# A change to a kernel

A Trainium2 kernel in raw Bass. Each change is traced through the code before it is run; then its result is given, and at the end why.

## The inputs

From the reference program:

~~~python
D_MODEL = 1024
BATCH = 1
SEQ = 256
DEPTH = 1
HEAD_DIM = 64
MIX_WIDTH = D_MODEL
A_WIDTH = D_MODEL // 4
A_HEADS = A_WIDTH // HEAD_DIM
A_DK = HEAD_DIM
A_DV = HEAD_DIM
B_WIDTH = D_MODEL // 2
B_BLOCKS = B_WIDTH // HEAD_DIM
B_CONV = 4
LRU_C = 8.0
C_WIDTH = MIX_WIDTH - A_WIDTH - B_WIDTH
C_HEADS = C_WIDTH // HEAD_DIM
C_DV = HEAD_DIM
C_DK = C_DV // 2
C_GATE_RANK = 16
C_GATE_NORM = 16.0
CHUNK = 64
D_FF = 2688
FFN_CONV = 3
EPS = 1e-6
F_FLOOR = 1e-20
IN_SIZES = (A_HEADS * A_DK, A_HEADS * A_DK, A_HEADS * A_DV, A_HEADS * A_DV,
            B_WIDTH, B_WIDTH,
            C_HEADS * C_DK, C_HEADS * C_DK, C_WIDTH, C_WIDTH, C_GATE_RANK)
IN_SPLITS = tuple(int(s) for s in np.cumsum(IN_SIZES)[:-1])
IN_COLS = int(sum(IN_SIZES))
DEPTH_2 = 2
BLK = 128
GRID_W = 64
WIN_HEADS = 4
WIN_KV_HEADS = 2
WINDOW = 128
MLA_HEADS = 4
MLA_Q_RANK = 256
MLA_KV_RANK = 128
MLA_NOPE = 64
MLA_ROPE = 32
MLA_V = 64
AX_HEADS = 4
AX_KV_HEADS = 2
DIFF_HEADS = 4
DIFF_QK = 32
def setup_inputs(seed=0):
    out = dict(first_inputs(seed))
    for name, value in second_inputs(seed + 1).items():
        if name != "x":
            out[name + "_2"] = value
    return out
def setup_inputs(seed=0):
    import zlib
    import numpy as np
    out = dict(_drawn_inputs(seed))
    spreads = {}
    factors = {'hgrn_norm': 3.765,
     'rg_b_a': 8.0,
     'rg_b_x': 4.866,
     'gla_b_gate': 4.128,
     'gla_norm': 3.719,
     'win_sink_2': 8.0,
     'mla_q_norm_2': 8.0,
     'mla_kv_norm_2': 8.0,
     'ax_q_norm_2': 8.0,
     'ax_k_norm_2': 8.0,
     'diff_subln_2': 8.0}
    for name, (base, spread) in spreads.items():
        noise = np.random.default_rng([zlib.crc32(name.encode()), seed]).standard_normal(out[name].shape)
        drawn = base * np.exp(spread * noise) if base else spread * noise
        out[name] = jnp.asarray(drawn.astype(out[name].dtype))
    for name, factor in factors.items():
        out[name] = (out[name] * factor).astype(out[name].dtype)
    return out
~~~

## The kernel

This version passes the check below. Parts that the changes do not touch are left out, as marked.

~~~python
from contextlib import ExitStack
import numpy as np
import concourse.bass as bass
from concourse import mybir
from concourse.alu_op_type import AluOpType as ALU
F32 = mybir.dt.float32
BF16 = mybir.dt.bfloat16
I32 = mybir.dt.int32
F32R = mybir.dt.float32r
ACT = mybir.ActivationFunctionType
X = mybir.AxisListType.X
P = 128
S = 256
M = S // P
D = 1024
KD = D // P
HALF = 512
HD = 64
A_Q, A_F, A_I, A_G, B_X, B_G, C_Q, C_K, C_V, C_G, C_LR = 0, 256, 512, 768, 1024, 1536, 2048, 2176, 2304, 2560, 2816
IN1 = 2832
LR_RANK = 16
# ... lines 22 to 44 left out
WCOLS = 256
# ... lines 46 to 51 left out
FFN_TILES = [FT1] + [FT2] * (2 * LAYERS)
BY_TOKENS = 2
# ... lines 54 to 60 stand in the diff
for _l in range(LAYERS):
    CHUNKS += [("ffn", 1 + 2 * _l, j) for j in range(FT2)]
    CHUNKS += [("in2", _l, j) for j in range(len(IN2_CHUNKS))] + [("out2", _l, j) for j in range(4)]
    CHUNKS += [("ffn", 2 + 2 * _l, j) for j in range(FT2)]
CHUNK_NO = {c: i for i, c in enumerate(CHUNKS)}
# ... lines 66 to 109 left out
class Signal:
    def __init__(self, sem):
        self.sem, self.n, self.at, self.counted = sem, 0, {}, False
    def one(self, event=None, by=1):
        self.n += by
        self.at[event] = self.n
        return by
    def dma(self, event=None):
        return self.one(event, 16)
# ... lines 119 to 123 left out
def program(nc, A, C, out):
    ctx = ExitStack()
    with ctx:
        def sb(name, shape, dt=F32):
            return ctx.enter_context(nc.sbuf_tensor(name, shape, dt))
        bank = [ctx.enter_context(nc.psum_tensor(f"bank{i}", [P, HALF], F32)) for i in range(8)]
        signals = []
        def signal(name):
            signals.append(Signal(ctx.enter_context(nc.semaphore(name))))
            return signals[-1]
# ... lines 134 to 137 left out
        bias_loaded = signal("biases_loaded")
        norm_rows_loaded, gains_loaded = signal("norm_rows_loaded"), signal("layer_gains_loaded")
# ... lines 140 to 145 stand in the diff
        gate_done, up_done, down_done, sum_done = (signal(n) for n in ("gate_done", "up_done", "down_done", "ffn_sum_done"))
        gate_side, gate_summed, up_side = signal("gate_side_copied"), signal("gate_summed"), signal("up_side_copied")
# ... lines 148 to 157 left out
        t_copied_v, t_copied_a = signal("features_copied_vector"), signal("features_copied_scalar")
        tok_copied_a = signal("tokens_copied_scalar")
# ... lines 160 to 183 left out
        hi_gu = [sb(f"hi_gu{i}", [P, KD * WCOLS], F32R) for i in range(2)]
        lo_gu = [sb(f"lo_gu{i}", [P, KD * WCOLS], F32R) for i in range(2)]
        st_dn = [sb(f"st_dn{i}", [P, D]) for i in range(2)]
# ... lines 187 to 189 left out
        xTh, xTl = xT[:, :, 0, :], xT[:, :, 1, :]
# ... lines 191 to 198 left out
        hi_dn = [over(f"hi_dn{i}", D, (at_down, at_proj)[i // 2] + 4 * D * (i % 2)) for i in range(RING)]
        lo_dn = [over(f"lo_dn{i}", D, (at_down, at_proj)[i // 2] + 4 * (KD * WCOLS + D * (i % 2))) for i in range(RING)]
# ... lines 201 to 261 left out
        lr, wup = c(S), c(P)
# ... lines 263 to 267 left out
        wab = [t_[:, :, :].rearrange("p a b -> p (a b)").rearrange("p (b j) -> p b j", b=4) for t_ in (nonlin, act32)]
# ... lines 269 to 297 left out
        SCALE_A, SCALE_B, SCALE_C, SCALE_D = HD ** -0.5, (NOPE + ROPE) ** -0.5, HD ** -0.5, 32 ** -0.5
        gv, at = {}, 0
# ... lines 300 to 305 stand in the diff
        mq = n[:, :, 0:384].rearrange("p m (h d) -> p m h d", d=96)
        mkk = n[:, :, 384:768].rearrange("p m (h d) -> p m h d", d=96)
# ... lines 308 to 330 left out
        def high_of(c):
            return (hi_out2 if third_place(c) else hi_out3) if outside_ring(c) else hi_gu[c % 2]
        def low_of(c):
# ... lines 334 to 341 stand in the diff
        def cols_view(t_, c):
            return t_[:, :].rearrange("p (k n) -> p k n", k=KD)[:, :, 0:width_of(c)]
        def pair_view(t_, c):
            return t_[:, :].rearrange("p (w k n) -> p w k n", w=2, k=KD)
        def split_view(t_, c):
            return t_[:, :] if width_of(c) == WCOLS else cols_view(t_, c)
        def split_views(tensors, c):
            kind, _, j = CHUNKS[c]
            heads = {2: 2, 6: 4, 7: 4}.get(j) if kind == "in2" else None
            if heads is None:
                return [tuple(split_view(t_, c) for t_ in tensors)]
            staged = tensors[0][:, :].rearrange("p (k a b d) -> p b k a d", k=KD, a=heads, b=2)
            kept = [t_[:, :].rearrange("p (k b a d) -> p b k a d", k=KD, a=heads, b=2) for t_ in tensors[1:]]
            return [(staged[:, b], *(t_[:, b] for t_ in kept)) for b in range(2)]
        def cols_source(c, c0, width):
            kind, st, j = CHUNKS[c]
            w = {"t": A["w_in"][0], "tok": A["w_in"][0], "out": A["w_out"][0], "in2": A["w_in_2"][st], "out2": A["w_out_2"][st]}[kind]
            return w[:, c0:c0 + width].rearrange("(k p) n -> p k n", p=P)
        def pieces_of(c):
# ... lines 361 to 363 left out
            return [({"t": (T_ORDER * 2)[j], "tok": TOK_ORDER[j % 4], "out": j * WCOLS, "out2": j * WCOLS}[kind], width_of(c))]
        def pair_source(c, w):
            _, f, j = CHUNKS[c]
            if f == 0:
                m = (A["ffn_w_gate"], A["ffn_w_val"])[w][0][:, j * P:(j + 1) * P]
            else:
                m = A["ffn_w_gu_2"][(f - 1) // 2, (f - 1) % 2][:, w * DFF2 + j * P:w * DFF2 + (j + 1) * P]
            return m.rearrange("(k p) n -> p k n", p=P)
        def down_source(g):
            f = max(i for i in range(len(FFN_FIRST)) if FFN_FIRST[i] <= g)
            m = A["ffn_w_down"][0] if f == 0 else A["ffn_w_down_2"][(f - 1) // 2, (f - 1) % 2]
# ... lines 375 to 380 left out
        def wait_low(eng, c):
            s = wt_low_p if c in low_by_pool else wt_low_v
            eng.wait_ge(s.sem, s[c])
# ... lines 384 to 394 left out
        def wait_used(eng, c):
            kind, st, j = CHUNKS[c]
            if kind == "ffn":
                eng.wait_ge(up_done.sem, up_done[tile_no(st, j)])
            elif kind == "t" or kind == "in2" and j in FEATURES2:
                eng.wait_ge(t_done.sem, t_done[c, 1 if width_of(c) == WCOLS else 0])
            else:
                eng.wait_ge(tok_done.sem, tok_done[c, 1])
# ... lines 403 to 417 left out
        def wait_summed(eng, i, m, h):
# ... lines 419 to 421 left out
            else:
                eng.wait_ge(tok_done.sem, tok_done[CHUNK_NO[kind, st, 2 * h + 1], m])
        def sync_program(sp):
            def load_cols(c):
                if c >= 2:
                    wait_low(sp, c - 2)
                at, ld = 0, wt_loaded[c % 2]
                for c0, width in pieces_of(c):
                    sp.dma_start(cols_view(st_gu[c % 2], c)[:, :, at:at + width], cols_source(c, c0, width)).then_inc(
                        ld.sem, ld.dma(c if at + width == width_of(c) else None))
                    at += width
            def load_pair(c):
                wait_low(sp, c - 2)
                ld = wt_loaded[c % 2]
                sp.dma_start(pair_view(st_gu[c % 2], c)[:, 0], pair_source(c, 0)).then_inc(ld.sem, ld.dma())
                sp.dma_start(pair_view(st_gu[c % 2], c)[:, 1], pair_source(c, 1)).then_inc(ld.sem, ld.dma(c))
            def load_down(g):
                if g >= 2:
                    sp.wait_ge(dn_low.sem, dn_low[g - 2])
                ld = dn_loaded[g % 2]
                sp.dma_start(st_dn[g % 2][:, :], down_source(g)).then_inc(ld.sem, ld.dma(g))
            def ffn_first_loads(f):
                for j in range(2):
                    load_pair(CHUNK_NO["ffn", f, j])
                if f in (2, 4):
                    sp.wait_ge(up_proj.sem, up_proj[(f - 2) // 2, 1, 1])
                for j in range(2):
                    load_down(tile_no(f, j))
            def norm_rows(i):
                sp.wait_ge(normed_v.sem, normed_v[i - 1, 1, 1])
                if i == 2:
                    sp.dma_start(gb[:, 0, :], all_partitions(A["norm_final"], D)).then_inc(norm_rows_loaded.sem, norm_rows_loaded.dma(i))
                else:
                    for w, name in enumerate(("ln_g_2", "ln_b_2")):
                        sp.dma_start(gb[:, w, :], all_partitions(A[name][(i - 3) // 3, (i - 3) % 3], D)).then_inc(
                            norm_rows_loaded.sem, norm_rows_loaded.dma(i))
            def ffn_loads(f):
                for j0 in range(2, FFN_TILES[f], 2):
# ... lines 460 to 462 left out
                    if f == 0 and j0 == 8:
                        sp.dma_start(staged_distances, C["distances"]).then_inc(bias_loaded.sem, bias_loaded.dma())
                    if f == 0 and j0 == 12:
                        sp.dma_start(staged_slopes, C["slopes"]).then_inc(bias_loaded.sem, bias_loaded.dma())
                    if f == 0 and j0 == 16:
                        sp.dma_start(rope, C["rope"].rearrange("p m a b -> p m (a b)")).then_inc(bias_loaded.sem, bias_loaded.dma("all"))
                        layer_vectors(0)
                    for j in here:
                        load_pair(CHUNK_NO["ffn", f, j])
                    for j in here:
                        load_down(tile_no(f, j))
            def layer_vectors(l):
                for at, name, block in ((0, "mla_q_norm_2", 0), (1, "mla_q_norm_2", 1), (2, "mla_kv_norm_2", 0)):
                    sp.dma_start(lat_gain[:, at:at + 1], A[name][l, block * P:(block + 1) * P].rearrange("(p a) -> p a", a=1)).then_inc(
                        gains_loaded.sem, gains_loaded.dma())
                for name in ("ax_q_norm_2", "ax_k_norm_2", "diff_subln_2", "win_sink_2"):
                    sp.dma_start(gv[name], all_partitions(A[name][l], gv[name].shape[1])).then_inc(gains_loaded.sem, gains_loaded.dma())
                sp.dma_start(gv["lam"], all_partitions(A["diff_lambda_2"][l].rearrange("a b -> (a b)"), 128)).then_inc(gains_loaded.sem, gains_loaded.dma())
                sp.dma_start(gv["init"], all_partitions(C["lam_init"][l], 2)).then_inc(gains_loaded.sem, gains_loaded.dma(l))
            for m in range(M):
                sp.dma_start(x[:, m, :], A["x"][0, m * P:(m + 1) * P, :]).then_inc(x_loaded[m].sem, x_loaded[m].dma(0))
            sp.dma_start(ident[:, :], C["ident"]).then_inc(ident_loaded.sem, ident_loaded.dma(0))
            load_cols(0)
            for name, count in PARS[1:]:
                v = A[name]
                v = v if len(v.shape) == 1 else (v.rearrange("a n -> (a n)") if len(v.shape) == 2 else v.rearrange("a b n -> (a b n)"))
                sp.dma_start(rows[PAR_AT[name]:PAR_AT[name] + count, :], v.rearrange("(a n) -> a n", n=P)).then_inc(rows_loaded.sem, rows_loaded.dma())
            sp.dma_start(rows2[0:3 * FT1, :], A["ffn_conv_w"].rearrange("a b n -> (a b n)").rearrange("(a n) -> a n", n=P)).then_inc(
                rows_loaded.sem, rows_loaded.dma())
# ... lines 492 to 506 stand in the diff
            ffn_first_loads(0)
            sp.wait_ge(h_low.sem, h_low[1, 1, 1])
            ffn_loads(0)
            for l in range(LAYERS):
                ffn_first_loads(1 + 2 * l)
                ffn_loads(1 + 2 * l)
                for j in range(len(IN2_CHUNKS)):
                    load_cols(CHUNK_NO["in2", l, j])
                    if j == 3:
                        sp.wait_ge(dn_low.sem, dn_low[tile_no(1 + 2 * l, FT2 - 1)])
                        sp.dma_start(wuq3, A["mla_w_uq_2"][l].rearrange("(k p) n -> p k n", p=P)).then_inc(up_weights_loaded.sem, up_weights_loaded.dma())
                        sp.dma_start(wukv2, A["mla_w_ukv_2"][l]).then_inc(up_weights_loaded.sem, up_weights_loaded.dma(l))
                for j in range(2):
                    load_cols(CHUNK_NO["out2", l, j])
                norm_rows(4 + 3 * l)
                for j in range(2, 4):
                    load_cols(CHUNK_NO["out2", l, j])
                ffn_first_loads(2 + 2 * l)
                if l + 1 < LAYERS:
                    sp.wait_ge(h_low.sem, h_low[("mix", l), 1, 1])
                    layer_vectors(l + 1)
                ffn_loads(2 + 2 * l)
            for m in range(M):
                for h in range(2):
                    sp.wait_ge(normed_v.sem, normed_v[LAST, m, h])
                    sp.dma_start(out[0, m * P:(m + 1) * P, h * HALF:(h + 1) * HALF], x[:, m, h * HALF:(h + 1) * HALF]).then_inc(
                        stored.sem, stored.dma((m, h)))
            sp.wait_ge(stored.sem, stored[1, 1])
        def pool_program(pool):
            def weights_low(c):
                pool.wait_ge(wt_high.sem, wt_high[c])
                for staged, high, low in split_views([st_gu[c % 2], high_of(c), low_of(c)], c):
                    i = pool.tensor_tensor(low, staged, high.bitcast(F32), ALU.subtract)
                i.then_inc(wt_low_p.sem, wt_low_p.one(c))
# ... lines 541 to 545 left out
            weights_low(0)
            def k_factors(lev):
# ... lines 548 to 554 stand in the diff
                    pool.wait_ge(scored.sem, scored[lev - 2, 1])
                pool.tensor_tensor(ks[:, z], gk, e3, ALU.mult).then_inc(k_decayed.sem, k_decayed.one(lev))
# ... lines 557 to 567 left out
            def rotate(m, a, b_, cosv, sinv, heads, event=None):
# ... lines 569 to 577 left out
                pool.tensor_tensor(a, a, t2, ALU.subtract).then_inc(own_p.sem, own_p.one())
# ... lines 579 to 613 left out
        def tensor_program(pe):
            def mm3(o, lhs, rhs, start, stop, **kw):
                pe.matmul(o, lhs[0], rhs[0], start=start, stop=False, **kw)
                pe.matmul(o, lhs[0], rhs[1], start=False, stop=False, **kw)
                return pe.matmul(o, lhs[1], rhs[0], start=False, stop=stop, **kw)
# ... lines 619 to 642 left out
            def t_block(c, z, b, first=False):
# ... lines 644 to 661 left out
                i.then_inc(t_done.sem, t_done.one((c, z)))
            def token_half(c, m, o, event=None):
# ... lines 664 to 670 left out
                i.then_inc(tok_done.sem, tok_done.one((c, m)))
# ... lines 672 to 675 left out
                g, c = tile_no(f, j), CHUNK_NO["ffn", f, j]
# ... lines 677 to 695 left out
            def gate_up_tokens(f, j, m, event=None, turned=None):
                g, c = tile_no(f, j), CHUNK_NO["ffn", f, j]
# ... lines 698 to 701 left out
                for k in range(KD):
# ... lines 703 to 706 left out
                    i = mm3(o, (xTh[:, k, ts], xTl[:, k, ts]), (hv[:, :, k, :], lv[:, :, k, :]), k == 0, k == KD - 1)
                done = tok_gate_up if m == 0 else up_done
                i.then_inc(done.sem, done.one(g))
            def down(f, j, m):
# ... lines 711 to 715 left out
                for h in range(2):
                    hs, ts = slice(h * HALF, (h + 1) * HALF), slice(m * P, (m + 1) * P)
                    i = mm3(bank[2 * m + h][:, :], (actTh[:, t, ts], actTl[:, t, ts]), (hi_dn[t][:, hs], lo_dn[t][:, hs]),
# ... lines 719 to 723 left out
            def ffn(f, i, src):
# ... lines 725 to 765 left out
            pe.wait_ge(t_copied_v.sem, t_copied_v["q0"])
            t_block(2, 0, 4)
# ... lines 768 to 785 stand in the diff
                            if z == 1:
                                pe.wait_ge(z_in.sem, z_in[0])
                        else:
                            pe.wait_ge(t_copied_a.sem, t_copied_a[c - 1, z])
                        t_block(c, z, 6 + z)
                else:
                    if j == 4:
                        pe.wait_ge(t_copied_a.sem, t_copied_a[c - 1, 1])
                    elif j in (5, 6):
                        pe.wait_ge(lru_gate_ok.sem, lru_gate_ok[6 - j, 1])
                    else:
                        pe.wait_ge(tok_copied_a.sem, tok_copied_a[c - 1, 1])
# ... lines 798 to 819 left out
                i.then_inc(o_done.sem, o_done.one((m, part)))
# ... lines 821 to 827 stand in the diff
            chunk(0)
            pe.wait_ge(t_copied_v.sem, t_copied_v["q2"])
            pe.wait_ge(t_copied_a.sem, t_copied_a["k2"])
            pe.wait_ge(forget_in.sem, forget_in[0])
            for lev in range(LEV_N):
# ... lines 833 to 837 left out
                if lev < LEV_N - 1:
# ... lines 839 to 845 stand in the diff
                    fill(7, 3)
# ... lines 847 to 856 left out
            def out_part(m, j, blocks):
                cn = CHUNK_NO["out", 0, j]
                hv, lv = cols_view(high_of(cn), cn), cols_view(low_of(cn), cn)
                ts = slice(m * P, (m + 1) * P)
                wait_low(pe, cn)
                for k in blocks:
                    i = mm3(bank[2 * m + j // 2][:, (j % 2) * WCOLS:(j % 2 + 1) * WCOLS], (xTh[:, k, ts], xTl[:, k, ts]), (hv[:, k, :], lv[:, k, :]),
                            k == 2 and j % 2 == 0, k == KD - 1, skip_group_check=True)
                if blocks[-1] == KD - 1:
                    i.then_inc(tok_done.sem, tok_done.one((cn, m)))
# ... lines 867 to 884 left out
            ffn(0, 1, n)
# ... lines 886 to 897 left out
            def mixers(l):
                i = 3 + 3 * l
                def half(c, z):
# ... lines 901 to 912 left out
                    p.then_inc(t_done.sem, t_done.one((cn, z)))
# ... lines 914 to 1040 left out
                def out_part(m, j, q):
# ... lines 1042 to 1049 left out
                    if q == 1:
                        p.then_inc(tok_done.sem, tok_done.one((cn, m)))
# ... lines 1052 to 1106 left out
        def scalar_program(act):
            def weights_high(c):
                act.wait_ge(wt_loaded[c % 2].sem, wt_loaded[c % 2][c])
                used = before_in_ring(c)
                if used is not None and used >= 0:
                    wait_used(act, used)
                for staged, high in split_views([st_gu[c % 2], high_of(c)], c):
                    i = act.activation(high, staged, ACT.Copy)
                i.then_inc(wt_high.sem, wt_high.one(c))
            def down_weights_high(g):
# ... lines 1117 to 1119 left out
                act.activation(hi_dn[g % RING][:, :], st_dn[g % 2][:, :], ACT.Copy).then_inc(dn_high.sem, dn_high.one(g))
            def turned_high(event, m, quads=(0, 1)):
                for q in quads:
                    act.wait_ge(h_turned.sem, h_turned[event, m, q])
                    act.activation(hT_quad(xTh, m, q), turn_bank(event, m, q)[:, :].rearrange("p (a b) -> p a b", a=4), ACT.Copy).then_inc(
                        h_high.sem, h_high.one((event, m, q)))
            def first_norm():
                for m in range(M):
# ... lines 1128 to 1131 left out
                    for q in ((0, 1) if m == 0 else (1,)):
                        qs_ = slice(q * HALF, (q + 1) * HALF)
                        act.activation(n[:, m, qs_], x[:, m, qs_], ACT.Copy, scale=rs[:, m:m + 1]).then_inc(normed_a.sem, normed_a.one((0, m, q)))
                    if m == 0:
                        act.wait_ge(first_cols_turned.sem, first_cols_turned[0])
                        act.activation(par1[:, 0:8], bank[0][:, 0:8], ACT.Copy).then_inc(first_cols_ok.sem, first_cols_ok.one(0))
# ... lines 1138 to 1174 left out
            def first_downs(f):
                if f % 2 == 0:
                    last = CHUNK_NO["out" if f == 0 else "out2", 0 if f == 0 else (f - 2) // 2, 3]
                    act.wait_ge(tok_done.sem, tok_done[last, 1])
                for j in range(2):
                    down_weights_high(tile_no(f, j))
            def ffn(f):
# ... lines 1182 to 1190 left out
                for j in range(by_tokens):
                    g = tile_no(f, j)
                    act.wait_ge(act_turned.sem, act_turned[g])
                    act.activation(actTh[:, g % RING, :], bank[4 + g % 2][:, S:2 * S], ACT.Copy).then_inc(prod_high.sem, prod_high.one(g))
                    weights_high(CHUNK_NO["ffn", f, j] + 2)
                    for jd in downs_after(f, j):
                        down_weights_high(tile_no(f, jd))
                for j in range(by_tokens, tiles):
# ... lines 1199 to 1201 left out
                    act.activation(nonlin[:, t, :], gate[:, S:2 * S], ACT.Copy).then_inc(gate_side.sem, gate_side.one(g))
# ... lines 1203 to 1211 left out
                    act.activation(act32[:, t, :], up[:, S:2 * S], ACT.Copy).then_inc(up_side.sem, up_side.one(g))
                    follows = CHUNK_NO["ffn", f, j] + 2 < len(CHUNKS)
                    if follows and j < tiles - 1:
                        weights_high(CHUNK_NO["ffn", f, j] + 2)
                    act.wait_ge(prod_done.sem, prod_done[g])
                    act.activation(actTh[:, g % RING, :], act32[:, t, :], ACT.Copy).then_inc(prod_high.sem, prod_high.one(g))
                    if follows and j == tiles - 1:
                        weights_high(CHUNK_NO["ffn", f, j] + 2)
# ... lines 1220 to 1222 left out
            act.dma_start(rows[0:8, :], A["norm_mix"].rearrange("a n -> (a n)").rearrange("(a n) -> a n", n=P)).then_inc(
                mix_gain_loaded.sem, mix_gain_loaded.dma(0))
            act.preload_act_table(ACT.Sqrt)
            first_norm()
            weights_high(1)
# ... lines 1228 to 1234 left out
            act.activation(spl, spl, ACT.Copy, scale=-8.0).then_inc(softplus_ok.sem, softplus_ok.one(0))
            act.wait_ge(t_done.sem, t_done[0, 1])
            act.activation(gq[:, 1, :], bank[5][:, 0:S], ACT.Copy).then_inc(t_copied_a.sem, t_copied_a.one("q1"))
# ... lines 1238 to 1254 stand in the diff
            act.wait_ge(own_a.sem, own_a.n)
            act.activation(a2, a2, ACT.Exp, scale=-1.0).then_inc(own_a.sem, own_a.one())
# ... lines 1257 to 1260 left out
            def decays(lev):
# ... lines 1262 to 1264 left out
                if lev > 1:
                    act.wait_ge(q_decayed.sem, q_decayed[lev - 1])
# ... lines 1267 to 1273 stand in the diff
                    act.activation(xp(b)[:, 3:3 + S] if j < 2 else gbt[:, b, :], bank[6 + z][:, 0:S], ACT.Copy).then_inc(
                        t_copied_a.sem, t_copied_a.one((c, z)))
                else:
                    act.wait_ge(tok_done.sem, tok_done[c, z])
# ... lines 1278 to 1284 stand in the diff
                dst, bias = ((ra, "rg_b_a"), (gi, "rg_b_x"))[g]
                for pair in range(2):
                    act.wait_ge(lru_gated.sem, lru_gated[g, pair])
                    for b in (2 * pair, 2 * pair + 1):
                        i = act.activation(dst[:, b, :], bank[6 + pair][:, (b % 2) * S:(b % 2 + 1) * S], ACT.Sigmoid, bias=col(bias, b))
                    i.then_inc(lru_gate_ok.sem, lru_gate_ok.one((g, pair)))
# ... lines 1291 to 1296 left out
            for z in range(2):
                half_chunk(0, z)
# ... lines 1299 to 1305 stand in the diff
                    decays(lev + 2)
                if lev == 6:
# ... lines 1308 to 1324 left out
                if lev == 5:
# ... lines 1326 to 1328 left out
                    i.then_inc(own_a.sem, own_a.one())
                    act.wait_ge(own_a.sem, own_a.n)
# ... lines 1331 to 1337 stand in the diff
            for b in range(4):
                w, sl = (len(BANK_HEADS[b]), BANK_SLOT[b]) if b < 2 else (1, BANK_SLOT[b])
                act.wait_ge(scored.sem, scored[LEV_N - 1, 0])
                act.activation(scoreT[:, 2, sl:sl + w, :], bank[b if b < 2 else 2 + b][:, 0:w * P].rearrange("p (a b) -> p a b", a=w), ACT.Copy).then_inc(
# ... lines 1342 to 1348 stand in the diff
            head_squares(1, 2, dd)
# ... lines 1350 to 1352 left out
            weights_high(CHUNK_NO["out", 0, 2])
            for j, dst in enumerate((0, 1, 6, 7)):
                act.wait_ge(heads_turned.sem, heads_turned[j])
                act.activation(xTh[:, dst, :], bank[4 + j][:, 0:S], ACT.Copy, scale=head_gain(j)).then_inc(heads_high.sem, heads_high.one(j))
            weights_high(CHUNK_NO["out", 0, 3])
# ... lines 1358 to 1360 left out
            ffn(0)
            norm(2)
            def mixers(l):
                def project(c, z):
                    cn, b = CHUNK_NO["in2", l, c], (bank[(0, 2)[c] + z] if c < 2 else bank[6 + z])
                    done = t_done if c in FEATURES2 else tok_done
                    act.wait_ge(done.sem, done[cn, z])
                    if c not in FEATURES2:
                        dst, src = copied_views(b, l, c, z)
                        p = act.activation(dst, src, ACT.Copy)
                    elif c == 5 or c == 3:
                        at = z if c == 5 else 2
                        act.activation(cT[:, at, :], b[:, 0:S], ACT.Copy, scale=lat_gain[:, at:at + 1])
                        p = act.activation(sqT[:, at, :], b[:, 0:S], ACT.Square)
                    else:
                        dst, scale = {2: (winq, SCALE_A), 6: (difq, SCALE_D), 7: (difk, 1.0)}[c]
                        p = act.activation(dst[:, z, :], b[:, 0:S], ACT.Copy, scale=scale)
# ... lines 1378 to 1391 left out
                def probabilities(u):
# ... lines 1393 to 1395 left out
                    act.activation(ptb[:, u % 2, :], bank[3][:, :], ACT.Copy).then_inc(prob_copied.sem, prob_copied.one((l, u)))
                project(0, 1)
                project(1, 1)
                weights_high(CHUNK_NO["in2", l, 3])
                act.wait_ge(axial_var.sem, axial_var[l])
                act.activation(hr[:, :, 2:8], hr[:, :, 2:8], ACT.Sqrt).then_inc(axial_dev.sem, axial_dev.one(l))
                weights_high(CHUNK_NO["in2", l, 4])
# ... lines 1403 to 1406 left out
                weights_high(CHUNK_NO["in2", l, 5])
# ... lines 1408 to 1412 left out
                for s in range(units):
# ... lines 1414 to 1421 left out
                    if s in (3, 5):
# ... lines 1423 to 1425 left out
                        act.activation(n[:, m, 0:384], bank[5][:, 0:384], ACT.Copy, scale=lat[:, m, 0:1]).then_inc(
# ... lines 1427 to 1449 left out
        def vector_program(dve):
            def weights_low(c):
                if c in low_by_pool:
                    return
                dve.wait_ge(wt_high.sem, wt_high[c])
                for staged, high, low in split_views([st_gu[c % 2], high_of(c), low_of(c)], c):
                    i = dve.tensor_tensor(low, staged, high.bitcast(F32), ALU.subtract)
                i.then_inc(wt_low_v.sem, wt_low_v.one(c))
            def down_weights_low(g):
                dve.wait_ge(dn_high.sem, dn_high[g])
                dve.tensor_tensor(lo_dn[g % RING][:, :], st_dn[g % 2][:, :], hi_dn[g % RING][:, :].bitcast(F32), ALU.subtract).then_inc(
# ... lines 1461 to 1463 left out
            def turned_low(event, m, quads=(0, 1)):
                for q in quads:
                    dve.wait_ge(h_high.sem, h_high[event, m, q])
                    dve.tensor_tensor(hT_quad(xTl, m, q), turn_bank(event, m, q)[:, :].rearrange("p (a b) -> p a b", a=4),
                                      hT_quad(xTh, m, q).bitcast(F32), ALU.subtract).then_inc(h_low.sem, h_low.one((event, m, q)))
# ... lines 1469 to 1569 left out
            def ffn(f):
# ... lines 1571 to 1578 left out
                for j in range(by_tokens):
                    g = tile_no(f, j)
                    dve.wait_ge(prod_high.sem, prod_high[g])
                    dve.tensor_tensor(actTl[:, g % RING, :], bank[4 + g % 2][:, S:2 * S], actTh[:, g % RING, :].bitcast(F32), ALU.subtract).then_inc(
                        prod_low.sem, prod_low.one(g))
                    weights_low(CHUNK_NO["ffn", f, j] + 2)
                    for jd in downs_after(f, j):
                        down_weights_low(tile_no(f, jd))
                for j in range(by_tokens, tiles):
# ... lines 1588 to 1607 left out
                    follows = CHUNK_NO["ffn", f, j] + 2 < len(CHUNKS)
                    if follows and j < tiles - 1:
                        weights_low(CHUNK_NO["ffn", f, j] + 2)
                    dve.wait_ge(prod_high.sem, prod_high[g])
                    dve.tensor_tensor(actTl[:, g % RING, :], act32[:, t, :], actTh[:, g % RING, :].bitcast(F32), ALU.subtract).then_inc(
                        prod_low.sem, prod_low.one(g))
                    if follows and j == tiles - 1:
                        weights_low(CHUNK_NO["ffn", f, j] + 2)
# ... lines 1616 to 1618 left out
            weights_low(1)
# ... lines 1620 to 1624 left out
            dve.tensor_tensor(lbt, bounds, bounds, ALU.subtract).then_inc(lb_diff.sem, lb_diff.one(0))
# ... lines 1626 to 1630 left out
            dve.tensor_tensor(lb, lbt, lbt, ALU.subtract).then_inc(own_v.sem, own_v.one())
            own()
            dve.tensor_scalar(oml, lb, -1.0, 1.0, ALU.mult, ALU.add).then_inc(lb_ok.sem, lb_ok.one(0))
            dve.wait_ge(t_done.sem, t_done[0, 0])
            dve.tensor_copy(gq[:, 0, :], bank[1][:, 0:S]).then_inc(t_copied_v.sem, t_copied_v.one("q0"))
# ... lines 1636 to 1642 stand in the diff
            dve.wait_ge(key_sig.sem, key_sig[0])
            dve.wait_ge(lb_ok.sem, lb_ok[0])
            for b in range(2):
                dve.tensor_scalar(gk[:, b, :], gk[:, b, :], oml[:, b:b + 1], None, ALU.mult)
                dve.tensor_scalar(lf[:, b, :], ee[:, b * S:(b + 1) * S], oml[:, b:b + 1], lb[:, b:b + 1], ALU.mult, ALU.add).then_inc(
# ... lines 1648 to 1659 stand in the diff
            own()
            dve.wait_ge(forget_log.sem, forget_log[0])
# ... lines 1662 to 1666 left out
            def decays(lev):
# ... lines 1668 to 1674 left out
                dve.tensor_tensor(dd.rearrange("p (n w) -> p n w", w=2 * s_), cw, mid, ALU.subtract).then_inc(dist_in.sem, dist_in.one(lev))
# ... lines 1676 to 1714 left out
            for lev in range(LEV_N - 1):
# ... lines 1716 to 1730 left out
                if lev == 6:
# ... lines 1732 to 1735 left out
                        k = dve.scalar_tensor_tensor(out=rm, in0=rm, scalar=1.0, in1=xpv[:, m, :, 0:S], op0=ALU.add, op1=ALU.mult)
                    k.then_inc(own_v.sem, own_v.one())
# ... lines 1738 to 1744 stand in the diff
            for b in range(4):
                dve.tensor_tensor_scan(gi[:, b, :], aa[:, b, :], ra[:, b, :], 0.0, ALU.mult, ALU.add).then_inc(lru_state.sem, lru_state.one(b))
# ... lines 1747 to 1749 left out
            weights_low(CHUNK_NO["out", 0, 0])
            dve.wait_ge(lru_high.sem, lru_high[0])
            dve.tensor_tensor(xTl[:, 2:6, :], gi, xTh[:, 2:6, :].bitcast(F32), ALU.subtract).then_inc(mix_low.sem, mix_low.one("lru"))
            head_sums(0, ee)
            gated(0)
            weights_low(CHUNK_NO["out", 0, 1])
# ... lines 1756 to 1765 left out
            weights_low(CHUNK_NO["out", 0, 2])
            for j, dst in enumerate((0, 1, 6, 7)):
                dve.wait_ge(heads_high.sem, heads_high[j])
                dve.scalar_tensor_tensor(out=xTl[:, dst, :], in0=bank[4 + j][:, 0:S], scalar=head_gain(j), in1=xTh[:, dst, :].bitcast(F32),
                                         op0=ALU.mult, op1=ALU.subtract).then_inc(mix_low.sem, mix_low.one(j))
            weights_low(CHUNK_NO["out", 0, 3])
            norm_behind_out(1, 0)
            first_downs(0)
            ffn(0)
            norm(2)
            def mixers(l):
                def project(c, z):
                    cn, b = CHUNK_NO["in2", l, c], (bank[(0, 2)[c] + z] if c < 2 else bank[6 + z])
                    done = t_done if c in FEATURES2 else tok_done
# ... lines 1780 to 1794 left out
                def lambda_and_sink():
# ... lines 1796 to 1803 left out
                    dve.tensor_tensor(lam, lexp[:, 0:1], lexp[:, 1:2], ALU.subtract).then_inc(own_v.sem, own_v.one())
# ... lines 1805 to 1980 left out
~~~

## The check

Each version is built for the chip and then run in the instruction-level simulator with its race detector on. The run must end, and the outputs must be finite and agree with the reference within bounds. A version can fail by a data race, a semaphore race, a deadlock, NaN or inf, wrong values, a read of memory that it has not written, or a refusal by the build. The simulator fills memory that was never written with NaN and refuses most reads of bytes that still belong to an earlier tile.

## Change 1, to the kernel above

~~~diff
--- before.py
+++ after.py
@@ -54,7 +54,7 @@
 FFN_FIRST = [sum(FFN_TILES[:f]) for f in range(len(FFN_TILES))]
 TAIL = 4
 RING = 4
-T_ORDER = [A_Q, A_F, C_Q, C_LR, B_X, B_X + 256, B_G, B_G + 256]
+T_ORDER = [A_Q, A_F, C_Q, B_X, B_X + 256, B_G, B_G + 256]
 TOK_ORDER = [A_I, A_G, C_V, C_G]
 CHUNKS = ([("t", 0, j) for j in range(len(T_ORDER))] + [("tok", 0, j) for j in range(len(TOK_ORDER))]
           + [("out", 0, j) for j in range(4)] + [("ffn", 0, j) for j in range(FT1)])
@@ -140,6 +140,7 @@
         up_weights_loaded, stored = signal("mla_weights_loaded"), signal("output_stored")
         wt_loaded = [signal(f"weights_loaded{i}") for i in range(2)]
         dn_loaded = [signal(f"down_loaded{i}") for i in range(2)]
+        lr_loaded, lr_high, lr_low, lr_done = (signal(n) for n in ("rank_loaded", "rank_high", "rank_low", "rank_product_done"))
         wt_high, wt_low_v, wt_low_p = signal("weights_high"), signal("weights_low_vector"), signal("weights_low_pool")
         dn_high, dn_low = signal("down_high"), signal("down_low")
         t_done, tok_done = signal("feature_product_done"), signal("token_product_done")
@@ -300,6 +301,7 @@
         for name, width in GAINS:
             gv[name] = gains[:, at:at + width]
             at += width
+        lr_st, lr_hi, lr_lo = (t_[:, 0:KD * LR_RANK] for t_ in (st_dn[0], hi_dn[0], lo_dn[0]))
         wuq3 = st_dn[0][:, 0:768].rearrange("p (k n) -> p k n", k=2)
         wukv2 = st_dn[1][:, 0:HALF]
         lsum, lexp, lam, nsink = small[:, 0, 0:2], small[:, 1, 0:2], small[:, 2, 0:1], small[:, 3, 0:4]
@@ -334,8 +336,6 @@
             return (lo_out2 if third_place(c) else lo_out3) if outside_ring(c) else lo_gu[c % 2]
         def width_of(c):
             kind, st, j = CHUNKS[c]
-            if kind == "t" and T_ORDER[j] == C_LR:
-                return LR_RANK
             if kind == "in2":
                 return sum(width for _, width in IN2_CHUNKS[j])
             return WCOLS
@@ -492,15 +492,18 @@
             sp.dma_start(rows2[3 * FT1:4 * FT1, :], A["ffn_conv_b"].rearrange("a n -> (a n)").rearrange("(a n) -> a n", n=P)).then_inc(
                 rows_loaded.sem, rows_loaded.dma("all"))
             load_cols(1)
+            sp.dma_start(lr_st.rearrange("p (k n) -> p k n", k=KD), A["w_in"][0].rearrange("(k p) n -> p k n", p=P)[:, :, C_LR:C_LR + LR_RANK]).then_inc(
+                lr_loaded.sem, lr_loaded.dma(0))
             sp.wait_ge(cleared_p.sem, cleared_p["gates"])
             for g, name in enumerate(("rg_w_a", "rg_w_x")):
                 for two in range(2):
                     sp.dma_start(wab[g][two * 64:two * 64 + 64, :, two * 64:two * 64 + 64],
                                  A[name][0].rearrange("(b t) i j -> t i b j", t=2)[two]).then_inc(gates_loaded.sem, gates_loaded.dma())
             sp.dma_start(wup[0:LR_RANK, :], A["gla_w_gate_up"][0]).then_inc(gates_loaded.sem, gates_loaded.dma("all"))
+            load_cols(2)
             sp.dma_start(masks, C["masks"].bitcast(F32)).then_inc(mask_loaded.sem, mask_loaded.dma())
             sp.dma_start(keep, C["keep"]).then_inc(mask_loaded.sem, mask_loaded.dma("all"))
-            for c in range(2, CHUNK_NO["ffn", 0, 0]):
+            for c in range(3, CHUNK_NO["ffn", 0, 0]):
                 load_cols(c)
             sp.wait_ge(lru_state.sem, lru_state[3])
             sp.dma_start(gb[:, 0, :], all_partitions(A["norm_ffn"][0], D)).then_inc(norm_rows_loaded.sem, norm_rows_loaded.dma(1))
@@ -548,7 +551,7 @@
                 z = lev % 2
                 pool.wait_ge(decay_ok.sem, decay_ok[lev])
                 if lev < LEV_N - 1:
-                    pool.wait_ge(wt_low_v.sem, wt_low_v[lev + 4])
+                    pool.wait_ge(wt_low_v.sem, wt_low_v[lev + 3])
                 else:
                     pool.wait_ge(lru_rem.sem, lru_rem[0])
                 if lev > 2:
@@ -768,18 +771,17 @@
             pe.wait_ge(t_copied_a.sem, t_copied_a["q1"])
             t_block(2, 1, 5)
             pe.wait_ge(t_copied_v.sem, t_copied_v["f0"])
-            wait_low(pe, 3)
+            pe.wait_ge(lr_low.sem, lr_low[0])
             for k in range(KD):
-                i = mm3(bank[6][0:P, 0:S], (hi_gu[1][:, :].rearrange("p (k n) -> p k n", k=KD)[:, k, 0:P],
-                                            lo_gu[1][:, :].rearrange("p (k n) -> p k n", k=KD)[:, k, 0:P]),
-                        (xTh[:, k, :], xTl[:, k, :]), k == 0, k == KD - 1)
-            i.then_inc(t_done.sem, t_done.one((3, 0)))
+                ks_ = slice(k * LR_RANK, (k + 1) * LR_RANK)
+                i = mm3(bank[6][0:LR_RANK, 0:S], (lr_hi[:, ks_], lr_lo[:, ks_]), (xTh[:, k, :], xTl[:, k, :]), k == 0, k == KD - 1)
+            i.then_inc(lr_done.sem, lr_done.one(0))
             pe.wait_ge(t_copied_a.sem, t_copied_a["lr"])
             pe.wait_ge(gates_loaded.sem, gates_loaded["all"])
             pe.wait_ge(t_copied_a.sem, t_copied_a["f1"])
             pe.matmul(bank[7][:, 0:S], wup[0:LR_RANK, :], lr[0:LR_RANK, :], start=True, stop=True).then_inc(z_done.sem, z_done.one(0))
             def chunk(j):
-                c = 4 + j
+                c = 3 + j
                 if j < 4:
                     for z in range(2):
                         if j == 0:
@@ -821,7 +823,7 @@
             def lru_gates(g):
                 for pair in range(2):
                     pe.wait_ge(lru_conv.sem, lru_conv[3])
-                    pe.wait_ge(tok_copied_a.sem, tok_copied_a[9 - g, pair])
+                    pe.wait_ge(tok_copied_a.sem, tok_copied_a[8 - g, pair])
                     for b in (2 * pair, 2 * pair + 1):
                         i = pe.matmul(bank[6 + pair][:, (b % 2) * S:(b % 2 + 1) * S], wab[g][:, b, :], xc[:, b, :], start=True, stop=True)
                     i.then_inc(lru_gated.sem, lru_gated.one((g, pair)))
@@ -839,7 +841,7 @@
                     scores(lev, 0, 0, 0)
                     scores(lev, 1, 1, 1)
                 else:
-                    pe.wait_ge(tok_copied_a.sem, tok_copied_a[11, 1])
+                    pe.wait_ge(tok_copied_a.sem, tok_copied_a[10, 1])
                     fill(7, 4)
                     pe.wait_ge(selected.sem, selected[lev - 1, 1, 0])
                     scores(lev, 0, 0, 1, (False,))
@@ -1238,17 +1240,18 @@
             weights_high(2)
             act.wait_ge(t_done.sem, t_done[1, 1])
             act.activation(zf[:, 1, :], bank[7][:, 0:S], ACT.Copy).then_inc(t_copied_a.sem, t_copied_a.one("f1"))
-            weights_high(3)
+            act.wait_ge(lr_loaded.sem, lr_loaded[0])
+            act.activation(lr_hi, lr_st, ACT.Copy).then_inc(lr_high.sem, lr_high.one(0))
             act.wait_ge(t_copied_v.sem, t_copied_v["f0"])
             act.wait_ge(t_copied_a.sem, t_copied_a["f1"])
             act.activation(ee[:, 0:512], zf.rearrange("p a b -> p (a b)"), ACT.Sigmoid).then_inc(forget_sig.sem, forget_sig.one(0))
             act.activation(gk[:, 0:2, :], zf, ACT.Sigmoid, scale=-1.0).then_inc(key_sig.sem, key_sig.one(0))
+            weights_high(3)
             act.wait_ge(t_done.sem, t_done[2, 1])
             act.activation(gk[:, 2, :], bank[5][:, 0:S], ACT.Copy).then_inc(t_copied_a.sem, t_copied_a.one("k2"))
+            act.wait_ge(lr_done.sem, lr_done[0])
+            act.activation(lr[0:LR_RANK, :], bank[6][0:LR_RANK, 0:S], ACT.Copy).then_inc(t_copied_a.sem, t_copied_a.one("lr"))
             weights_high(4)
-            act.wait_ge(t_done.sem, t_done[3, 0])
-            act.activation(lr[0:LR_RANK, :], bank[6][0:LR_RANK, 0:S], ACT.Copy).then_inc(t_copied_a.sem, t_copied_a.one("lr"))
-            weights_high(5)
             act.wait_ge(z_in.sem, z_in[0])
             act.wait_ge(forget_in.sem, forget_in[0])
             act.activation(a2, z2, ACT.Abs).then_inc(own_a.sem, own_a.one())
@@ -1267,7 +1270,7 @@
                     act.wait_ge(k_decayed.sem, k_decayed[lev - 1])
                 act.activation(ee, dd, ACT.Exp, scale=-1.0).then_inc(decay_ok.sem, decay_ok.one(lev))
             def half_chunk(j, z):
-                c = 4 + j
+                c = 3 + j
                 if j < 4:
                     b = 2 * (j % 2) + z
                     act.wait_ge(t_done.sem, t_done[c, z])
@@ -1278,7 +1281,7 @@
                     act.activation(ig[:, z, (j - 4) * 256:(j - 3) * 256], bank[6 + z][:, 0:WCOLS], ACT.Copy).then_inc(
                         tok_copied_a.sem, tok_copied_a.one((c, z)))
             def last_tap(b):
-                act.wait_ge(t_copied_a.sem, t_copied_a[4 + b // 2, 1])
+                act.wait_ge(t_copied_a.sem, t_copied_a[3 + b // 2, 1])
                 act.activation(xc[:, b, :], xp(b)[:, 3:3 + S], ACT.Identity, scale=col("rg_conv_w", 12 + b), bias=col("rg_conv_b", b)).then_inc(
                     lru_tap.sem, lru_tap.one(b))
             def lru_gates(g):
@@ -1299,7 +1302,7 @@
             decays(1)
             for lev in range(LEV_N):
                 if lev < LEV_N - 2:
-                    weights_high(lev + 6)
+                    weights_high(lev + 5)
                 if lev + 1 < 8:
                     half_chunk(lev + 1, 0)
                 if lev + 2 < LEV_N:
@@ -1331,7 +1334,7 @@
                     act.activation(ra, aa, ACT.Square).then_inc(lru_square.sem, lru_square.one(0))
                 if lev == 6:
                     act.activation(gbt, gbt, ACT.Gelu_apprx_tanh).then_inc(lru_gelu.sem, lru_gelu.one(0))
-            act.wait_ge(tok_copied_a.sem, tok_copied_a[11, 1])
+            act.wait_ge(tok_copied_a.sem, tok_copied_a[10, 1])
             for m in range(M):
                 act.activation(sil[:, m, :].rearrange("p (a b) -> p a b", a=2),
                                ig[:, m, :].rearrange("p (a b) -> p a b", a=4)[:, 1:4:2, :], ACT.Silu).then_inc(gate_silu.sem, gate_silu.one(m))
@@ -1342,7 +1345,7 @@
                     last_copied.sem, last_copied.one(b))
             weights_high(CHUNK_NO["out", 0, 1])
             act.wait_ge(lru_out.sem, lru_out[0])
-            act.wait_ge(tok_done.sem, tok_done[11, 1])
+            act.wait_ge(tok_done.sem, tok_done[10, 1])
             act.activation(xTh[:, 2:6, :], gi, ACT.Copy).then_inc(lru_high.sem, lru_high.one(0))
             act.preload_act_table(ACT.Sqrt)
             head_squares(0, 0, ee)
@@ -1636,7 +1639,8 @@
             weights_low(2)
             dve.wait_ge(t_done.sem, t_done[1, 0])
             dve.tensor_copy(zf[:, 0, :], bank[6][:, 0:S]).then_inc(t_copied_v.sem, t_copied_v.one("f0"))
-            weights_low(3)
+            dve.wait_ge(lr_high.sem, lr_high[0])
+            dve.tensor_tensor(lr_lo, lr_st, lr_hi.bitcast(F32), ALU.subtract).then_inc(lr_low.sem, lr_low.one(0))
             dve.wait_ge(t_done.sem, t_done[2, 0])
             dve.tensor_scalar(gq[:, 2, :], bank[4][:, 0:S], 32 ** -0.5, None, ALU.mult).then_inc(t_copied_v.sem, t_copied_v.one("q2"))
             dve.wait_ge(forget_sig.sem, forget_sig[0])
@@ -1648,12 +1652,12 @@
                     own_v.sem, own_v.one())
             own()
             dve.tensor_scalar(lf[:, 0:2, :], lf[:, 0:2, :], F_FLOOR, None, ALU.max).then_inc(forget_in.sem, forget_in.one(0))
-            weights_low(4)
+            weights_low(3)
             dve.wait_ge(z_done.sem, z_done[0])
             dve.tensor_scalar(z2, bank[7][:, 0:S], col("gla_b_gate"), None, ALU.add).then_inc(z_in.sem, z_in.one(0))
             dve.wait_ge(z_in.sem, z_in[0])
             dve.tensor_scalar(z3, z2, 0.0, 1.0 / 16, ALU.min, ALU.mult).then_inc(own_v.sem, own_v.one())
-            weights_low(5)
+            weights_low(4)
             dve.wait_ge(z_log.sem, z_log[0])
             own()
             dve.scalar_tensor_tensor(out=lf[:, 2, :], in0=a2, scalar=-1.0 / 16, in1=z3, op0=ALU.mult, op1=ALU.add).then_inc(own_v.sem, own_v.one())
@@ -1738,7 +1742,7 @@
                     own()
                     dve.tensor_scalar(ra, ra, -1.0, 2.0 ** -116, ALU.mult, ALU.max).then_inc(lru_rem.sem, lru_rem.one(0))
                 if lev < 6:
-                    weights_low(lev + 6)
+                    weights_low(lev + 5)
                 if lev + 2 < LEV_N:
                     factors(lev + 2, gq, qs, q_decayed)
             dve.wait_ge(lru_u.sem, lru_u[0])
~~~

### Trace

1. Hunks in order.
- `T_ORDER` loses `C_LR`, so t chunks become 0..6, tok 7..10, out 11..14, and ffn 0 starts at 15 instead of 16. Every `c % 2` after chunk 2 flips.
- Four new semaphores: `lr_loaded`, `lr_high`, `lr_low`, `lr_done`.
- `lr_st, lr_hi, lr_lo` are the first 128 columns of `st_dn[0]`, `hi_dn[0]`, `lo_dn[0]`.
- `width_of` loses its 16-wide case.
- SP: the rank DMA goes after `load_cols(1)`, `load_cols(2)` moves before the masks, and the loop starts at 3.
- Pool: `wt_low_v[lev + 4]` becomes `[lev + 3]`.
- PE: the rank product reads the new views and writes `bank[6][0:16]`; `c = 3 + j`; `8 - g`; `[10, 1]`.
- ACT: the rank copy replaces one `weights_high`; the others are renumbered; `c = 3 + j`; `3 + b // 2`; `lev + 5`; `[10, 1]` three times counting the PE one.
- DVE: rank low part; `weights_low` 3, 4 and `lev + 5`.

2. Numbering. In `chunk(j)`, j=0 gives c=3 (B_X), j=3 gives c=6 (B_G+256), j=4 gives c=7 (A_I), j=7 gives c=10 (C_G). The old values were 4, 7, 8 and 11 for the same columns. `CHUNK_NO` is built from `CHUNKS`, so out and ffn numbers follow by themselves. `pieces_of` indexes `(T_ORDER * 2)[j]`, now of length 14. For t, tok, out and out2, j is at most 6, so this stays in range; the lines for the other kinds are left out.

3. Does any moved index name a missing event? `tok_copied_a[8 - g, pair]` gives 8 for g=0 and 7 for g=1. PE waits `lru_gate_ok[6 - j, 1]`: j=5 (c=8) waits g=1, which must follow chunk 7; j=6 (c=9) waits g=0, which must follow chunk 8. These agree. `last_tap(b)` reads `t_copied_a[3 + b // 2, 1]`, chunks 3 and 4, the two B_X chunks. `[10, 1]` is the last tok chunk. PE at j=4 waits `t_copied_a[6, 1]`, which `half_chunk(3, 1)` increments.

4. The staging loop. ACT calls `weights_high` 1, 2, 3, 4, then `lev + 5`. The DVE loop `if lev < 6: weights_low(lev + 5)` gives 5..10. The ACT bound is `LEV_N - 2`; if that is 7, its loop gives 5..11, and the last is ("out", 0, 0). Previously DVE's loop went to 11, again the last tok chunk. Chunk 5 at lev 0 needs hi_gu[1] free of chunk 3: `half_chunk(0, z)` has already waited `t_done[3, z]`. In the middle, lev 3 stages chunk 8, which reuses chunk 6's place; the distance to `half_chunk` is unchanged. Pool's `wt_low_v[lev + 3]` names chunks from 5 upward, which are signalled by DVE provided `low_by_pool` does not hold them. That set's definition is left out; DVE's direct calls and the old `lev + 4` waits show DVE doing the same chunks.

5. Rank staging: who writes the bytes first? The SP DMA fills `lr_st` as [128, 8, 16] from `w_in` columns 2816..2831. Both sides have shape p, k, n, and the inner run is 64 bytes. ACT waits `lr_loaded` (16) and writes `lr_hi`. DVE waits `lr_high` and writes `lr_lo`. PE waits `lr_low`, so it has both halves transitively. Slice `k*16:(k+1)*16` matches the DMA's (k n) order. All 128 columns are written before being read.

6. Is the product legal? The stationary operand is [128, 16] and the moving one [128, 256]; the output is 16 partitions by 256 fp32, 1 KiB in one bank. The hi/lo tensors are bitcast to F32 elsewhere exactly as here, and `down` feeds the same tensors to `mm3`. The old form used 128 columns, of which only 16 were wanted. The Trainium skill's page on TensorE makes the load time depend on the column count and gives no minimum column count, so 16 outputs are acceptable as far as anything stated goes. ACT then reads only partitions 0..15, which is what was written.

7. PSUM bank 6. DVE reads it for "f0", and PE waits `t_copied_v["f0"]` before the rank product. ACT reads it after `lr_done`; PE waits `t_copied_a["lr"]` before the gate matmul, hence before `t_block(3, 0, 6)`. Bank 7: PE waits "f1" before writing z, and j=0, z=1 waits `z_in`. No pair of accesses is left open.

8. Could the waits form a ring? ACT: `weights_high(2)`, f1, `lr_loaded`, `lr_hi`, f0, sigmoids, `weights_high(3)`, `t_done[2, 1]`, `lr_done`, lr copy, `weights_high(4)`, `z_in`. `weights_high(3)` needs load 3, which needs `wt_low_v[1]` from DVE's early `weights_low(1)`. `lr_done` needs `lr_low`; DVE does it after f0 and before `t_done[2, 0]`, needing only `lr_high`, which ACT has issued already. `weights_high(4)` needs load 4, thus low(2), done before. DVE's `weights_low(3)` follows `forget_in` and needs `wt_high[3]`, which ACT issues without waiting for `forget_in`. `z_done` needs the lr copy, issued by ACT before it waits on `z_in`. `weights_low(4)` comes after `z_in` is signalled. The order is acyclic.

9. SP: `load_cols(2)` waits chunk 0's low part, which pool does first. Loads 3, 4 and 5 wait low 1, 2 and 3, all reached by step 8. Each of the two `wt_loaded` semaphores sees increasing chunks, 1, 3, 5 and 0, 2, 4; chunk c is loaded only after c-2's low part, which itself follows the load's full count. So no count can be met by another load's partial completions.

10. hi_gu[1] reuse: chunk 3 now overwrites chunk 1. With ring distance two, `wait_used` asks `t_done[1, 1]`, and ACT has waited that for "f1" anyway. DVE's low write follows `wt_high[3]`. Closed.

11. `st_dn[0]` again: `load_down(0)` has no wait, since `if g >= 2` is false. Could it overwrite `lr_st` while it is being read? Before `ffn_first_loads(0)`, SP waits `lru_state[3]`, a DVE scan far behind the `lr_lo` subtraction on a FIFO engine. DVE meanwhile passed `z_done`, which PE gave after `lr_low`, and ACT's read was covered by `lr_high`. The overwrite is ordered.

12. `hi_dn[0]` and `lo_dn[0]` are made by `over` at `at_down`, so they share bytes with something else. Later ACT writers there follow ACT's own `lr_done` wait, and a low-part writer follows a later `wt_high`. `down_weights_high(0)` waits the last out product. What else occupies `at_down` this early is in left-out lines and cannot be settled here; no printed line shows a live tensor on it.

13. Parity from chunk 15 onward: `load_pair`, `high_of` and `wt_loaded` all use `c % 2` together. `outside_ring`, `third_place` and `before_in_ring` are only partly printed; no printed line uses a fixed parity for them. Down tiles use `tile_no`, which has not moved.

14. Weighing: renumbering, order, bank use and staging all agree. The riskiest new access is the early use of `st_dn[0]` and the overlaid `hi_dn[0]`/`lo_dn[0]`; the staging part is closed by `sp.wait_ge(lru_state.sem, lru_state[3])` and the product part by ACT's `lr_done` wait. The remaining doubt is an unseen neighbour at `at_down`. The forecast is that the version passes.

Verdict before the run: it passes the check (chance of passing: 77 in 100).

### Result

The version passed the check. It also gave the right result on a Trainium2 chip.

## Why change 1 passed

A near version deadlocked:

~~~text
DeadlockException: Deadlock detected!
simulate(): machine quiescent with 11 timeline(s) still parked — deadlock:
  Core 0: DVE waits for ACT, ACT waits for PE, PE waits for DVE.
  Core 0: DVE is stuck at I-11662 (TensorTensor, kernel.py:1756): lru_high (Sem205) is 0 and must be >= 1. ACT I-9122 (Activation, kernel.py:1349) would add 1, but ACT is stuck at it.
  Core 0: ACT is stuck at I-9122 (Activation, kernel.py:1349): token_product_done (Sem129) is 8 and must be >= 13. PE I-988 (Matmult, kernel.py:621) would add 1, but comes 69 instructions after I-914, where PE is stuck; 39 more instructions would add to it.
[cut]
~~~

From that version to this one:

~~~diff
--- before.py
+++ after.py
@@ -1346,5 +1346,5 @@
             weights_high(CHUNK_NO["out", 0, 1])
             act.wait_ge(lru_out.sem, lru_out[0])
-            act.wait_ge(tok_done.sem, tok_done[11, 1])
+            act.wait_ge(tok_done.sem, tok_done[10, 1])
             act.activation(xTh[:, 2:6, :], gi, ACT.Copy).then_inc(lru_high.sem, lru_high.one(0))
             act.preload_act_table(ACT.Sqrt)
~~~

The easiest place to break was a chunk number written as a literal. Dropping `C_LR` makes the token chunks 7 to 10, so number 11, once the last token chunk, now names ("out", 0, 0). The build raises no missing key, because `out_part` records `tok_done.one((cn, m))` for that chunk too.

The near version kept `tok_done[11, 1]` in ACT's wait before `act.activation(xTh[:, 2:6, :], gi, ACT.Copy)`. The message shows ACT stuck there at 8 of 13. Eight is four token chunks times two, all done. Thirteen can come only after output products, and those read `xTh`, whose blocks 2 to 5 that very activation fills. DVE waits for `lru_high` from the same activation, ACT waits for PE, and PE waits for DVE, likely for the low part `mix_low["lru"]`; PE's own wait is cut from the message.

`tok_done[10, 1]` is met at 8, after the last token product has read the old `xTh`. So it orders the overwrite without waiting on a later consumer.

The deciding rule comes from the code: a wait must name an event whose producer does not depend on the instruction behind the wait. The message confirms it.

The trace in hindsight. The forecast was right. Steps 1 to 3 carry it: the renumbering to 7..10 and 11..14, and "`[10, 1]` is the last tok chunk". Step 3 closed the index without noting that 11 still exists as an output chunk, so a stale `tok_done[11, 1]` would hang, not fail on a missing name. Step 8 walked only the early waits and step 14 ranked the `st_dn[0]` staging as riskiest.

Steps 4, 12 and 13 rested on left-out lines: `low_by_pool`, the tenant of `at_down`, and `outside_ring`. The pass settles those for the simulator's check, and the chip gave the right result too.

To carry over. When an entry is removed from a list that numbers later events, check each literal index kept by a wait: it may still name a valid event, now one produced downstream of the waiting instruction.
